# A change to a kernel

A Trainium2 kernel in raw Bass. Each change is traced through the code before it is run; then its result is given, and at the end why.

## The inputs

From the reference program:

~~~python
D_MODEL = 1024
BATCH = 1
SEQ = 512
DEPTH = 2
MIX_WIDTH = D_MODEL
CONV_WIDTH = MIX_WIDTH // 2
CONV_GROUPS = 8
CONV_K = 3
RET_HEADS = 4
RET_WIDTH = MIX_WIDTH - CONV_WIDTH
RET_HEAD_DIM = RET_WIDTH // RET_HEADS
CHUNK = 128
D_FF = 4 * D_MODEL
ROPE_BASE = 10000.0
EPS = 1e-6
N_MOD = 6
IN_SIZES = (CONV_WIDTH, CONV_WIDTH, CONV_WIDTH, RET_WIDTH, RET_WIDTH, RET_WIDTH, RET_WIDTH)
IN_COLS = sum(IN_SIZES)
IN_SPLITS = [int(s) for s in np.cumsum(IN_SIZES)[:-1]]
kernel_name = "hybrid_shortconv_retention_adaln_trunk"
_drawn_inputs = setup_inputs
def setup_inputs(seed: int = 0) -> dict:
    key = jax.random.key(seed)
    ks = jax.random.split(key, 14)
    f32 = jnp.float32
    x = jax.random.normal(ks[0], (BATCH, SEQ, D_MODEL), f32)
    c = jax.random.normal(ks[1], (BATCH, D_MODEL), f32)
    norm1_g = 1.0 + 0.05 * jax.random.normal(ks[2], (DEPTH, D_MODEL), f32)
    w_in = jax.random.normal(ks[3], (DEPTH, D_MODEL, IN_COLS), f32) * D_MODEL ** -0.5
    conv_w = jax.random.normal(ks[4], (DEPTH, CONV_K, CONV_WIDTH), f32) * CONV_K ** -0.5
    ret_norm_g = 1.0 + 0.05 * jax.random.normal(ks[5], (DEPTH, RET_WIDTH), f32)
    w_out = jax.random.normal(ks[6], (DEPTH, MIX_WIDTH, D_MODEL), f32) * MIX_WIDTH ** -0.5
    norm2_g = 1.0 + 0.05 * jax.random.normal(ks[7], (DEPTH, D_MODEL), f32)
    w_up = jax.random.normal(ks[8], (DEPTH, D_MODEL, D_FF), f32) * D_MODEL ** -0.5
    w_down = jax.random.normal(ks[9], (DEPTH, D_FF, D_MODEL), f32) * D_FF ** -0.5
    w_ada = jax.random.normal(ks[10], (DEPTH, D_MODEL, N_MOD * D_MODEL), f32) * (0.5 * D_MODEL ** -0.5)
    b_ada = 0.02 * jax.random.normal(ks[11], (DEPTH, N_MOD * D_MODEL), f32)
    final_g = 1.0 + 0.05 * jax.random.normal(ks[12], (D_MODEL,), f32)
    return {"x": x, "c": c, "norm1_g": norm1_g, "w_in": w_in, "conv_w": conv_w,
            "ret_norm_g": ret_norm_g, "w_out": w_out, "norm2_g": norm2_g,
            "w_up": w_up, "w_down": w_down, "w_ada": w_ada, "b_ada": b_ada,
            "final_g": final_g}
def setup_inputs(seed=0):
    import zlib
    import numpy as np
    out = dict(_drawn_inputs(seed))
    spreads = {}
    factors = {'ret_norm_g': 5.365}
    for name, (base, spread) in spreads.items():
        noise = np.random.default_rng([zlib.crc32(name.encode()), seed]).standard_normal(out[name].shape)
        drawn = base * np.exp(spread * noise) if base else spread * noise
        out[name] = __import__('jax').numpy.asarray(drawn.astype(out[name].dtype))
    for name, factor in factors.items():
        out[name] = (out[name] * factor).astype(out[name].dtype)
    return out
~~~

## The kernel

This version passes the check below. Parts that the changes do not touch are left out, as marked.

~~~python
from contextlib import ExitStack
import concourse.bass as bass
from concourse import mybir
P = 128
D = 1024
T = 512
DEPTH = 2
KT = D // P
HEADS = 4
EPS = 1e-6
SLOTS = 4
UNITS = 100
STEPS = UNITS // SLOTS
MODS = 6 * KT
TOKEN_TILES = T // P
HALVES = (slice(0, T // 2), slice(T // 2, T))
WHOLE = slice(0, T)
HALVES_D = (slice(0, D // 2), slice(D // 2, D))
# ... lines 19 to 21 left out
CHUNK = 4
# ... lines 23 to 35 left out
C_G1, C_G2, C_CONV, C_RET = 0, 8, 16, 28
PARAMS = 32
# ... lines 38 to 43 left out
def trunk(nc, xT, c_cols, weights, ada, params, bias, final_g, identity, tables, outT):
    with ExitStack() as ctx:
        def sb(name, shape, dt=F32):
            return ctx.enter_context(nc.sbuf_tensor(name, shape, dt))
        def sem(name):
            return ctx.enter_context(nc.semaphore(name))
        arena_at = -(-nc.sbuf_base // 32) * 32
        arena = sb("arena", [P, 16, D])
# ... lines 52 to 91 left out
        x = sb("x", [P, KT, T])
        h_hi = sb("h_hi", [P, KT, T], F32R)
        h_lo = sb("h_lo", [P, KT, T], F32R)
        w_raw = sb("w_raw", [P, SLOTS, D])
        w_hi = sb("w_hi", [P, SLOTS, D], F32R)
        w_lo = sb("w_lo", [P, SLOTS, D], F32R)
        ada_at = -(-nc.sbuf_base // 32) * 32
        ada_raw = sb("ada_raw", [P, SLOTS, D])
        s_hi = nc.alloc_sbuf_tensor_at("s_hi", [P, 4, T], F32R, offset=ada_at + 2 * D * 4)
        tab_at = -(-nc.sbuf_base // 32) * 32
        tab = sb("tab", [P, tables.shape[1]])
# ... lines 103 to 107 left out
        ident = sb("ident", [P, P])
        c_col = sb("c_col", [P, 2, KT])
        c_act = sb("c_act", [P, D])
        par = sb("par", [P, DEPTH * PARAMS])
        bia = sb("bia", [P, DEPTH * MODS])
        fin_g = sb("fin_g", [P, KT])
        mod = sb("mod", [P, MODS])
        ada_sum = sb("ada_sum", [P, 2])
# ... lines 116 to 121 stand in the diff
        eps = sb("eps", [P, 1])
        vsum = sb("vsum", [P, HEADS])
        ones = sb("ones", [P, P])
        mean_d = sb("mean_d", [P, 1])
        mean_e = sb("mean_e", [P, P], F32R)
        buf_a = sb("buf_a", [P, 2, T])
        buf_b = sb("buf_b", [P, 2, T])
        ring = [buf_a[:, 0, :], buf_a[:, 1, :], buf_b[:, 0, :], buf_b[:, 1, :]]
        ssum = sb("ssum", [P, T])
        std = sb("std", [P, TOKEN_TILES])
        rstd = sb("rstd", [P, TOKEN_TILES])
        z = sb("z", [P, T + 2])
        ps = ctx.enter_context(nc.psum_tensor("ps", [P, 8, T], F32))
# ... lines 135 to 137 left out
        STAT, RMS, O = 4, 5, 7
        OUT_BANK = ((6, 7, 0, 1), (2, 3, 6, 7))
        QK_BANK = (4, 5, 2, 3)
        LAST_BANK = ((0, 1, 2, 3, 6, 7, 0, 1), (2, 3, 6, 7, 2, 3, 6, 7))
        S1, S2, S3, S4 = range(4)
        T1, T2, T3, T4 = range(4)
        C11, M7, C12, C21 = range(4)
# ... lines 145 to 153 stand in the diff
        ada_in = [sem(f"ada_in{i}") for i in range(SLOTS)]
        consts = sem("consts")
        c_exp, c_step, c_ps, c_ready = sem("c_exp"), sem("c_step"), sem("c_ps"), sem("c_ready")
        w_hi_done = sem("w_hi_done")
        w_lo_done = sem("w_lo_done")
        pe_half = sem("pe_half")
        pe_unit = sem("pe_unit")
        ada_done = sem("ada_done")
        x_squared, x_added = sem("x_squared"), sem("x_added")
        sh_product, sh_summed, sh_ready = sem("sh_product"), sem("sh_summed"), sem("sh_ready")
        sc_summed = sem("sc_summed")
        mod_added = sem("mod_added")
        evac_act = sem("evac_act")
        evac_dve = sem("evac_dve")
        xs_hi, xs_lo = sem("xs_hi"), sem("xs_lo")
        sq_ready = sem("sq_ready")
        ssum_added = sem("ssum_added")
# ... lines 171 to 176 stand in the diff
        c2_added = sem("c2_added")
        s_raw, s_hi_done, s_split = sem("s_raw"), sem("s_hi_done"), sem("s_split")
        t_raw, t_hi_done, t_split = sem("t_raw"), sem("t_hi_done"), sem("t_split")
        rope_step = sem("rope_step")
        rope_done = sem("rope_done")
        v_ready, v_summed = sem("v_ready"), sem("v_summed")
        v_centered = sem("v_centered")
# ... lines 184 to 199 left out
        def _(sp):
            def load_weight(l, step, j, free=True):
                u = l * UNITS + step * SLOTS + (SLOTS + j)
                if free:
                    sp.wait_ge(w_lo_done, u + 1)
                sp.dma_start(w_raw[:, j, :], weights[bass.ds(below(u, DEPTH * UNITS), 1), :, :].rearrange("a p n -> p (a n)")
                             ).then_inc(w_in[j], 16)
            def load_ada(b, slot, since):
                sp.wait_ge(ada_done, b + (SLOTS - since + 1))
                sp.dma_start(ada_raw[:, slot, :],
                             ada[bass.ds(below(b + FIRST_MODS, DEPTH * MODS), 1), :, :].rearrange("a p n -> p (a n)")
                             ).then_inc(ada_in[slot], 16)
            def load_step(l, step, adas, b, since=SLOTS):
                for j in range(SLOTS):
                    load_weight(l, step, j)
                    for a in range(j * adas // SLOTS, (j + 1) * adas // SLOTS):
                        load_ada(b + a, a % since, since)
# ... lines 217 to 243 stand in the diff
                for j in range(SLOTS):
                    load_weight(l, 0, j, free=l > 0)
                if l < 1:
                    at = slice(HEADS * T, HEADS * T + 2 * T)
                    sp.dma_start(tab[:, at], tables[:, at]).then_inc(rope_in, 16)
                for j in range(SLOTS):
                    load_ada(b0 + j, j, SLOTS)
                at = slice(0, HEADS * T)
                sp.dma_start(tab[:, at], tables[:, at]).then_inc(decay_in, 16)
                load_step(l, 1, 4, b0 + 4)
                load_step(l, 2, 4, b0 + 8)
                with sp.Fori(0, HEADS) as i:
# ... lines 256 to 283 left out
            for half, at in enumerate(HALVES):
                for k in range(0, KT, 2):
                    sp.wait_ge(out_ready, half * KT + k + 2)
# ... lines 287 to 290 left out
        def _(pe):
# ... lines 292 to 297 left out
            def unit(u, j, bank, hi, lo, k0=0, first=True, last=True, high=w_hi, low=w_lo):
                pe.wait_ge(w_lo_done, u + (SLOTS + 1))
                for k in range(KT):
                    mm = three(bank, j, k, hi[:, k0 + k, :], lo[:, k0 + k, :], first and k == 0, last and k == KT - 1,
                               high=high, low=low)
                mm.then_inc(pe_unit, 1)
            def unit_half(j, bank, half, hi, lo, k0=0, first=True, last=True):
                for k in range(KT):
                    mm = three(bank, j, k, hi[:, k0 + k, :], lo[:, k0 + k, :], first and k == 0, last and k == KT - 1,
# ... lines 307 to 311 left out
            def mean_squares(n, half, added, tiles=2):
                pe.wait_ge(ssum_added, added + 2)
                for t in range(half * 2, half * 2 + tiles):
                    mm = nc.tensor.matmul(ps[:, STAT, t:t + 1], ssum[:, t * P:(t + 1) * P], mean_d[:],
                                          start=True, stop=True, skip_group_check=True)
                mm.then_inc(stat_ps, 1)
            def spread(n, half, at):
                pe.wait_ge(norm_r, n * 4 + half * 2)
                nc.tensor.matmul(ps[:, RMS, at], ones[:], ssum[:, at], start=True, stop=True).then_inc(rinv_ps, 1)
            def v_tile(k, t, units, start, last, own=False):
                a, b = units
                out = ps[:, t, a * P:b * P].rearrange("p (a n) -> p a n", n=P)
                hh, hl = h_hi[:, k, t * P:(t + 1) * P], h_lo[:, k, t * P:(t + 1) * P]
                high, low = (v_hi, v_lo) if own and b == 2 else (w_hi, w_lo)
                wh, wl = high[:, a:b, k * P:(k + 1) * P], low[:, a:b, k * P:(k + 1) * P]
                nc.tensor.matmul(out, hh, wh, start=start, stop=False, skip_group_check=True)
                nc.tensor.matmul(out, hh, wl, start=False, stop=False, skip_group_check=True)
                return nc.tensor.matmul(out, hl, wh, start=False, stop=last, skip_group_check=True)
            def v_end(k0, tiles, xs=None):
                for units in ((0, 2), (2, 4)):
                    for k in range(k0, KT):
                        if xs is not None and units[0] == 0:
                            pe.wait_ge(xs_lo, xs + (k + 1))
                        for t in tiles:
                            mm = v_tile(k, t, units, False, k == KT - 1, own=xs is not None)
# ... lines 337 to 339 left out
            def v_step(u, xs, n, added):
                for units in ((0, 2), (2, 4)):
                    for j in range(*units):
                        pe.wait_ge(w_lo_done, u + (j + SLOTS + 1))
                    for part in ([0, 1],) if units[0] == 0 else ([0], [1]):
                        for k in range(KT):
                            if units[0] == 0:
                                pe.wait_ge(xs_lo, xs + (k + 1))
                            for t in part:
                                mm = v_tile(k, t, units, units[0] == 0 and k == 0, k == KT - 1, own=True)
# ... lines 350 to 362 left out
            def first_step(u, xs, n, added):
# ... lines 364 to 387 left out
                for j in range(SLOTS):
                    for k in range(4, KT):
                        if j == 0:
                            pe.wait_ge(xs_lo, xs + (KT + k + 1))
                        mm = product(1, j, k)
                    mm.then_inc(pe_unit, 1)
            def down(u, u_split, evac, group):
                pe.wait_ge(xs_lo, u_split)
                for j in (2, 3):
# ... lines 397 to 399 left out
                    for m in range(2):
                        for k in range(CHUNK):
                            mm = three(2 * j + m, j, CHUNK * m + k, u_hi[:, CHUNK * group + k, :],
                                       u_lo[:, CHUNK * group + k, :], k == 0, k == CHUNK - 1)
                    mm.then_inc(pe_unit, 1)
            def down_half(j, half, evac):
                for m in (2 * j, 2 * j + 1):
                    bank = LAST_BANK[half][m]
# ... lines 408 to 411 left out
                    for k in range(CHUNK):
                        mm = three(bank, j, CHUNK * (m % 2) + k, u_hi[:, CHUNK + k, :], u_lo[:, CHUNK + k, :],
                                   k == 0, k == CHUNK - 1, HALVES[half])
                    if half and m % 2:
                        mm.then_inc(pe_unit, 1)
                    else:
                        mm.then_inc(pe_half, 1)
            def pair(u, l, p, evac):
                def product(bank, w_high, w_low, high, low, first=False):
                    out = ps[:, bank, HALVES[0]]
                    for k in range(4):
# ... lines 423 to 425 left out
                        mm = nc.tensor.matmul(out, wl, high(k), start=False, stop=k == 3, skip_group_check=True)
# ... lines 427 to 431 left out
                def mixed(bank, w_high, w_low, t, first=False):
                    return product(bank, w_high, w_low, lambda k: t_hi[:, t, k, :], lambda k: t_lo[:, t, k, :], first)
                pe.wait_ge(evac_act, evac)
                pe.wait_ge(c2_added, l * (2 * PAIRS) + p * 2 + 4)
                pe.wait_ge(w_lo_done, u + (SLOTS + 1))
# ... lines 437 to 446 left out
                pe.wait_ge(w_lo_done, u + (SLOTS + 2))
                mixed(C21, w_hi[:, 1, T:2 * T], w_lo[:, 1, T:2 * T], T4).then_inc(pair_ps, 1)
                pe.wait_ge(s_split, l * (4 * PAIRS) + p * 4 + 4)
                pe.wait_ge(pair_copied, l * (4 * PAIRS) + p * 4 + 4)
                product(C12, s_hi[:, S4, :], s_lo[:, S4, :], lambda k: h_hi[:, 4 + k, HALVES[1]],
                        lambda k: h_lo[:, 4 + k, HALVES[1]]).then_inc(pe_unit, 2)
            pe.sem_inc(pe_unit, SLOTS)
            pe.sem_inc(o_ps, 1)
            pe.wait_ge(consts, 1)
            for i in range(2):
# ... lines 457 to 473 stand in the diff
                for j in range(2 * SLOTS):
                    if j in (2, 3):
                        pe.wait_ge(v_centered, l * TOKEN_TILES + j)
                    elif j >= SLOTS:
                        pe.wait_ge(evac_act, ea + (EA_QK + j - SLOTS + 1))
                    early = l == 0 and j < 2
                    unit(u0 + (U_QK + j), j % SLOTS, QK_BANK[j % SLOTS], h_hi, h_lo,
                         high=v_hi if early else w_hi, low=v_lo if early else w_lo)
                with pe.Fori(0, HEADS) as h:
                    uh = u0 + h * SLOTS + U_HEAD
                    pe.wait_ge(evac_act, ea + h * 2 + (EA_HEAD - 1))
                    unit(uh, 0, 0, h_hi, h_lo)
# ... lines 486 to 488 left out
                    for jt in range(TOKEN_TILES - 1):
# ... lines 490 to 493 left out
                        for i, (k, q) in enumerate(((k_hi, q_hi), (k_hi, q_lo), (k_lo, q_hi))):
                            mm = nc.tensor.matmul(out, k[:, keys], q[:, queries], start=(i == 0), stop=(i == 2),
                                                  skip_group_check=True)
                        if jt != 2:
                            mm.then_inc(s_ps, 1)
                    nc.tensor.matmul(ps[:, S_BANK[3], S_COL[3]:S_COL[3] + P], k_last[:],
                                     qkT[:, bass.ds(h * 2, 1), 3 * P:T].rearrange("p a t -> p (a t)"),
                                     start=False, stop=True, skip_group_check=True).then_inc(s_ps, 1)
# ... lines 502 to 504 left out
                    for jt in range(TOKEN_TILES):
                        pe.wait_ge(s_ready, l * 16 + h * 4 + (jt + 1))
                        n = T - jt * P
                        mm = nc.tensor.matmul(ps[:, O, jt * P:T], v_cur[:, jt * P:(jt + 1) * P],
                                              s_T[:, S_AT[jt]:S_AT[jt] + n], start=(jt == 0), stop=(jt == 3),
                                              skip_group_check=True)
                    mm.then_inc(o_ps, 1)
# ... lines 512 to 518 left out
                for k0, k1 in ((0, 6), (6, KT)):
                    for j in range(SLOTS):
                        if k0 == 0:
                            pe.wait_ge(w_lo_done, u0 + (U_OUT + j + SLOTS + 1))
                        for k in range(k0, k1):
                            if j == 0:
                                pe.wait_ge(xs_lo, xs + (XS_Y + k + 1))
                            mm = three(j, j, k, y_hi[:, k, :], y_lo[:, k, :], k == 0, k == KT - 1)
# ... lines 527 to 572 left out
        def _(act):
# ... lines 574 to 585 left out
            def norm_root(n, half, tiles=2):
                act.wait_ge(stat_ps, n * 2 + half)
                t = slice(half * 2, half * 2 + 2) if tiles == 2 else slice(0, tiles)
                nc.scalar.activation(std[:, t], ps[:, STAT, t], ACT.Sqrt, bias=eps[:, 0:1]).then_inc(norm_std, 1)
            def high(n, which, half, k):
                shift = 2 * k if which == 0 else M_SH2 + k
                act.wait_ge(xr_ready, n * 16 + (half * KT + k - 7))
                nc.scalar.activation(h_hi[:, k, HALVES[half]], (xr_all[:, k, :] if which else ring[k % 4])[:, HALVES[half]],
                                     ACT.Identity,
                                     bias=mod[:, shift:shift + 1]).then_inc(xs_hi, 1)
            def square(added, s, xk, at=WHOLE):
                act.wait_ge(ssum_added, added + s + 1)
                nc.scalar.activation(buf_a[:, s % 2, at], xk, ACT.Square).then_inc(sq_ready, 1)
            def between(l, step, n, which, squares):
# ... lines 600 to 603 left out
                norm_root(n, 0)
                if which:
                    split_hi(l, step, 0)
                    split_hi(l, step, 1)
# ... lines 608 to 612 left out
                split_hi(l, step, 2)
# ... lines 614 to 616 left out
                split_hi(l, step, 3)
                norm_root(n, 1)
                for k in range(KT):
                    high(n, which, 1, k)
            act.sem_inc(std_ready, 1)
            act.wait_ge(c_in, 32)
            nc.scalar.activation(c_col[:, 1, :], c_col[:, 0, :], ACT.Exp, scale=-1.0).then_inc(c_exp, 1)
# ... lines 624 to 643 stand in the diff
                nc.scalar.activation(mod[:, 2 * k:2 * k + 1], sh_sum[:, k:k + 1], ACT.Identity,
                                     bias=bia[:, 2 * k:2 * k + 1]).then_inc(sh_ready, 1)
# ... lines 646 to 665 stand in the diff
                for j in range(SLOTS):
# ... lines 667 to 673 stand in the diff
                        nc.scalar.copy((w_hi if l else v_hi)[:, j, :], w_raw[:, j, :]).then_inc(w_hi_done, 1)
                    else:
                        split_hi(l, 0, j)
                if l > 0:
                    act.wait_ge(evac_dve, l * ED + 2)
                    for i in range(2):
                        nc.scalar.copy(ps[:, 6 + i, :], c_act[:, HALVES_D[i]]).then_inc(c_ready, 1)
                for i in range(2):
                    for j in range(SLOTS):
                        bank = QK_BANK[j]
                        pe_has(l, i * 4 + (U_QK + j))
                        act.wait_ge(rope_done, l * 8 + i * 4 + (j + 1))
                        nc.scalar.copy(buf_b[0:64, j % 2, :], ps[64:128, bank, :])
                        nc.scalar.copy(buf_b[64:128, j % 2, :], ps[0:64, bank, :])
                        nc.scalar.copy(buf_a[:, j % 2, :], ps[:, bank, :]).then_inc(evac_act, 1)
# ... lines 689 to 691 left out
                with act.Fori(0, HEADS) as h:
                    n = l * HEADS + h
                    pe_has(l, h * 4 + U_HEAD)
                    nc.scalar.activation(egr[:], ps[:, 0, :], ACT.Exp, scale=-1.0)
                    nc.scalar.copy(gr[:], ps[:, 0, :]).then_inc(evac_act, 1)
                    split_hi(l, h + 3, 0)
                    pe_has(l, h * 4 + (U_HEAD + 1))
                    nc.scalar.copy(cc, ps[:, 1, :]).then_inc(evac_act, 1)
# ... lines 700 to 702 left out
                    nc.scalar.activation(buf_a[:, 0, :], ps[:, O, :], ACT.Square).then_inc(osq_ready, 1)
                    act.wait_ge(osq_ready, n + 1)
                    nc.scalar.copy(osq_hi[:], buf_a[:, 0, :]).then_inc(osq_hi_done, 1)
                    split_hi(l, h + 3, 2)
                    act.wait_ge(var_ps, n + 1)
                    nc.scalar.activation(buf_a[:, 1, :], ps[:, STAT, :], ACT.Sqrt, bias=eps[:, 0:1]).then_inc(std_ready, 1)
# ... lines 709 to 711 left out
                    nc.scalar.copy(y_hi[:, bass.ds(h * 2, 1), :].rearrange("p a t -> p (a t)"), conv).then_inc(xs_hi, 1)
                    act.wait_ge(gate_step, n * 3 + 3)
                    nc.scalar.copy(y_hi[:, bass.ds(h * 2 + 1, 1), :].rearrange("p a t -> p (a t)"), buf_b[:, 1, :]
                                   ).then_inc(xs_hi, 1)
# ... lines 716 to 758 left out
                def pair_step(i, q):
                    p, step = i * 4 + q, i * 4 + (10 + q)
# ... lines 761 to 828 left out
        def _(dve):
# ... lines 830 to 835 left out
            def reduce_ada(use, slot, j, pair, by=c_act[:]):
# ... lines 837 to 839 left out
                nc.vector.tensor_tensor_reduce(out=ada_raw[:, slot, :], in0=ada_raw[:, slot, :], in1=by,
                                               scale=1.0, scalar=0.0, op0=ALU.mult, op1=ALU.add,
                                               accum_out=ada_sum[:, j:j + 1]).then_inc(ada_done, 1)
# ... lines 843 to 864 left out
            def norm_scale(n, half, tiles=2):
                t0 = half * 2 if tiles == 2 else 0
# ... lines 867 to 894 left out
            def between(l, step, xs, n, which, rest):
# ... lines 896 to 912 left out
                dve.wait_ge(w_lo_done, l * UNITS + (step * SLOTS + 2 * SLOTS + 2))
# ... lines 914 to 917 left out
            def final(half):
                at = HALVES[half]
                dve.wait_ge(fin_in, 16)
                dve.wait_ge(rinv_ps, 4 * DEPTH + half)
                for k in range(KT):
                    nc.vector.scalar_tensor_tensor(out=x[:, k, at], in0=x[:, k, at], scalar=fin_g[:, k:k + 1],
                                                   in1=rinv[:, at], op0=ALU.mult, op1=ALU.mult).then_inc(out_ready, 1)
            def qk_low(l, h):
                dve.wait_ge(qk_hi_done, l * HEADS + h + 1)
                nc.vector.tensor_tensor(q_lo[:], qkT[:, bass.ds(h * 2, 1), :].rearrange("p a t -> p (a t)"),
                                        q_hi[:].bitcast(F32), ALU.subtract)
                nc.vector.tensor_tensor(k_lo[:], qkT[:, bass.ds(h * 2 + 1, 1), :].rearrange("p a t -> p (a t)"),
                                        k_hi[:].bitcast(F32), ALU.subtract).then_inc(qk_split, 1)
            def center_v(l, i, t):
# ... lines 932 to 935 left out
                dve.wait_ge(v_centered, l * TOKEN_TILES + (i + 1))
                vp = ps[:, t, :].rearrange("p (h e) -> p h e", e=P)
                nc.vector.tensor_reduce(vsum[:], vp, AX_X, ALU.add).then_inc(v_summed, 1)
                dve.wait_ge(v_summed, l * TOKEN_TILES + (i + 1))
                nc.vector.scalar_tensor_tensor(
                    out=v_tok[:, :, t * P:(t + 1) * P], in0=vsum[:].unsqueeze(2).to_broadcast([P, HEADS, P]),
                    scalar=-1.0 / P, in1=vp, op0=ALU.mult, op1=ALU.add).then_inc(v_centered, 1)
            def residual(m, bank, gate_col, at=WHOLE):
# ... lines 944 to 950 stand in the diff
            dve.sem_inc(c2_added, 4)
            for s in (v_centered, o_read, conv_step):
                dve.sem_inc(s, 1)
            nc.vector.memset(eps[:], EPS)
            nc.vector.memset(z[:], 0.0)
            nc.vector.memset(mean_d[:], 1.0 / D)
            nc.vector.memset(ones[:], 1.0).then_inc(consts, 1)
            dve.wait_ge(c_exp, 1)
            nc.vector.tensor_scalar(c_col[:, 1, :], c_col[:, 1, :], 1.0, None, ALU.add).then_inc(c_step, 1)
            dve.wait_ge(c_step, 1)
            nc.vector.reciprocal(c_col[:, 1, :], c_col[:, 1, :]).then_inc(c_step, 1)
            dve.wait_ge(c_step, 2)
            nc.vector.tensor_tensor(c_col[:, 1, :], c_col[:, 0, :], c_col[:, 1, :], ALU.mult).then_inc(c_step, 1)
            dve.wait_ge(c_step, 3)
            for i in range(2):
                at = slice(i * TOKEN_TILES, (i + 1) * TOKEN_TILES)
                nc.vector.tensor_tensor(ada_raw[:, 0, HALVES_D[i]].rearrange("p (a b) -> p a b", b=P),
# ... lines 968 to 1035 stand in the diff
                    else:
                        split_lo(l, 0, j)
                for i in range(2):
                    center_v(l, i, 2 + i)
                    split_lo(l, 0, 2 + i)
                center_v(l, 2, 0)
                center_v(l, 3, 1)
                dve.wait_ge(c_ready, l * 2 + 2)
# ... lines 1044 to 1053 left out
                with dve.Fori(0, HEADS) as h:
                    n = l * HEADS + h
                    dve.wait_ge(decay_in, l * 16 + 16)
                    for jt in range(TOKEN_TILES):
# ... lines 1058 to 1074 left out
                    nc.vector.tensor_tensor(z[:, 2:T + 2], ps[:, 2, :], cc, ALU.mult).then_inc(evac_dve, 1)
# ... lines 1076 to 1129 left out
                def t_first():
# ... lines 1131 to 1135 left out
                    for k in range(4):
                        mm = nc.vector.scalar_tensor_tensor(out=t_of(T3, k), in0=xr_all[:, 4 + k, HALVES[1]],
# ... lines 1138 to 1140 left out
                def t_second():
                    for t, of, half, seen in ((T2, T1, 1, 2), (T4, T2, 0, 4)):
                        dve.wait_ge(t_raw, l * 5 + seen)
                        for k in range(4):
                            mm = nc.vector.scalar_tensor_tensor(out=t_of(t, k), in0=xr_all[:, 4 + k, HALVES[half]],
# ... lines 1146 to 1213 left out
                def pair_step(i, q):
                    p, step = i * 4 + q, i * 4 + (10 + q)
# ... lines 1216 to 1283 left out
                if l < DEPTH - 1:
                    for j in range(2):
                        dve.wait_ge(w_hi_done, l * UNITS + (25 * SLOTS + j + 1))
                        nc.vector.tensor_tensor(v_lo[:, j, :], w_raw[:, j, :], v_hi[:, j, :].bitcast(F32), ALU.subtract
                                                ).then_inc(w_lo_done, 1)
# ... lines 1289 to 1310 left out
        def _(pool):
            def clear_sum(n):
                pool.wait_ge(rinv_ps, n * 2 - 1)
                zero = z[:, 0:1].to_broadcast([P, T])
                nc.gpsimd.tensor_tensor(ssum[:], zero, zero, ALU.add).then_inc(ssum_clear, 1)
            def add_square(n, added, s, slot, at=WHOLE):
# ... lines 1317 to 1319 left out
                nc.gpsimd.tensor_tensor(ssum[:, at], ssum[:, at], buf_a[:, slot, at], ALU.add).then_inc(ssum_added, 1)
            def split_lo(l, step, j):
                pool.wait_ge(w_hi_done, l * UNITS + step * SLOTS + (SLOTS + j + 1))
                nc.gpsimd.tensor_tensor(w_lo[:, j, :], w_raw[:, j, :], w_hi[:, j, :].bitcast(F32), ALU.subtract
                                        ).then_inc(w_lo_done, 1)
            pool.sem_inc(ssum_added, 2)
            pool.sem_inc(rope_done, 2)
# ... lines 1327 to 1341 stand in the diff
            for l in range(DEPTH):
                def current(h, n, roped):
                    zero = z[:, 0:1].to_broadcast([P, T])
                    pool.wait_ge(rope_done, l * 8 + roped)
                    pool.wait_ge(o_ps, n + 1)
                    nc.gpsimd.tensor_tensor(k_last[:], qkT[:, bass.ds(h * 2 + 1, 1), 3 * P:T].rearrange("p a t -> p (a t)"),
                                            z[:, 0:1].to_broadcast([P, P]), ALU.add)
                    pool.wait_ge(v_centered, n + 2)
                    nc.gpsimd.tensor_tensor(v_cur[:], v_tok[:, bass.ds(h, 1), :].rearrange("p a t -> p (a t)"),
                                            zero, ALU.add).then_inc(cur_ready, 1)
                for j in range(2 * SLOTS):
                    a, b = buf_a[:, j % 2, :], buf_b[:, j % 2, :]
                    pool.wait_ge(evac_act, l * EA + (EA_QK + j + 1))
                    nc.gpsimd.tensor_tensor(a, a, cos, ALU.mult)
                    nc.gpsimd.tensor_tensor(b, b, sin, ALU.mult).then_inc(rope_step, 1)
                    pool.wait_ge(rope_step, l * 8 + (j + 1))
                    nc.gpsimd.tensor_tensor(qkT[:, j, :], a, b, ALU.add).then_inc(rope_done, 1)
# ... lines 1359 to 1363 left out
                for s in range(SQ_MIX):
                    if s == 8:
                        pool.wait_ge(w_lo_done, l * UNITS + (8 * SLOTS + 2 * SLOTS + 1))
# ... lines 1367 to 1379 left out
    half = P // 2
# ... lines 1381 to 1386 left out
    return np.ascontiguousarray(np.concatenate([p.astype(np.float32) for p in parts], axis=1))
# ... lines 1388 to 1390 left out
def weight_stream(w_in, w_out, w_up, w_down):
    import numpy as np
    units = []
    for l in range(DEPTH):
# ... lines 1395 to 1405 left out
        for c in range(1, CHUNKS + 1):
            below = [np.concatenate([down[m, CHUNK * (c - 1):CHUNK * c] for m in (2 * i, 2 * i + 1)]) for i in range(4)]
# ... lines 1408 to 1411 left out
    out = np.empty((len(units), P, KT, P), np.float32)
    for i, u in enumerate(units):
        out[i] = u.transpose(1, 0, 2)
    return out.reshape(len(units), P, D)
def kernel(x, c, norm1_g, w_in, conv_w, ret_norm_g, w_out, norm2_g, w_up, w_down, w_ada, b_ada, final_g):
    import numpy as np
    import concourse.bacc as bacc
    from concourse.bass_utils import run_bass_kernel_spmd
    cols = lambda a: np.asarray(a).reshape(-1, P).T
    params = []
    for l in range(DEPTH):
        params += [cols(norm1_g[l]), cols(norm2_g[l]),
                   np.asarray(conv_w[l]).reshape(3, HEADS, P).transpose(2, 1, 0).reshape(P, 12), cols(ret_norm_g[l])]
# ... lines 1425 to 1431 stand in the diff
        "params": np.concatenate(params, axis=1),
        "bias": cols(b_ada)[:, mods],
        "final_g": cols(final_g),
        "identity": np.eye(P, dtype=np.float32),
        "tables": shape_tables(),
    }
    arrays = {k: np.ascontiguousarray(v) for k, v in arrays.items()}
# ... lines 1439 to 1444 left out
    return np.ascontiguousarray(result.results[0]["outT"].reshape(D, T).T).reshape(1, T, D)
~~~

## The check

Each version is built for the chip and then run in the instruction-level simulator with its race detector on. The run must end, and the outputs must be finite and agree with the reference within bounds. A version can fail by a data race, a semaphore race, a deadlock, NaN or inf, wrong values, a read of memory that it has not written, or a refusal by the build. The simulator fills memory that was never written with NaN and refuses most reads of bytes that still belong to an earlier tile.

## Change 1, to the kernel above

~~~diff
--- before.py
+++ after.py
@@ -116,6 +116,7 @@
         sh_sum = sb("sh_sum", [P, KT])
         sc_sum = sb("sc_sum", [P, KT])
         sc_bias = sb("sc_bias", [P, KT])
+        sc_gain = sb("sc_gain", [P, KT])
         warm = sb("warm", [P, 1])
         gm = sb("gm", [P, 2, KT])
         sh_step = sb("sh_step", [P, 4])
@@ -145,9 +146,16 @@
         rinv = ps[:, RMS, :]
         c_row = ps[:, 6:8, :].rearrange("p a t -> p (a t)")
         squared = [ps[:, i, :] for i in range(4)]
-        xr = ps[:, STAT, :]
+        pair_banks = ps[:, STAT:RMS + 1, :].rearrange("p a t -> p (a t)")
+        first_rinv_all = pair_banks[:, T // 2:T // 2 + T]
+        first_rinv_at = [first_rinv_all[:, at] for at in HALVES]
+        first_stats = [pair_banks[:, 0:2], pair_banks[:, T + T // 2:T + T // 2 + 2]]
+        xr = ps[:, STAT:RMS + 1, :].rearrange("p a (h t) -> p (a h) t", h=2)[:, ::3, :]
+        xr_first = buf_a[:, 0, :]
+        def halved(a):
+            return a.rearrange("p (h t) -> p h t", h=2)
         c_in, par_in, fin_in, rope_in, decay_in = sem("c_in"), sem("par_in"), sem("fin_in"), sem("rope_in"), sem("decay_in")
-        x_in = [sem(f"x_in{i}") for i in range(2)]
+        x_in = [sem(f"x_in{i}") for i in range(4)]
         sh_in = [sem(f"sh_in{i}") for i in range(KT)]
         sc_in = [sem(f"sc_in{i}") for i in range(KT)]
         w_in = [sem(f"w_in{i}") for i in range(SLOTS)]
@@ -171,6 +179,8 @@
         ssum_clear = sem("ssum_clear")
         stat_ps, norm_std, norm_r, rinv_ps = sem("stat_ps"), sem("norm_std"), sem("norm_r"), sem("rinv_ps")
         gm_ready = sem("gm_ready")
+        first_stat, first_std, first_r, first_rinv = sem("first_stat"), sem("first_std"), sem("first_r"), sem("first_rinv")
+        first_xr, first_lo = sem("first_xr"), sem("first_lo")
         xr_ready = sem("xr_ready")
         pair_ps = sem("pair_ps")
         pair_copied = sem("pair_copied")
@@ -217,27 +227,31 @@
             sp.dma_start(c_col[:, 0, :], c_cols).then_inc(c_in, 16)
             sp.dma_start(ident[:], identity).then_inc(c_in, 16)
             def load_x(i):
-                sp.dma_start(x[:, 4 * i:4 * i + 4, :], xT[4 * i:4 * i + 4, :, :].rearrange("k p t -> p k t")
-                             ).then_inc(x_in[i], 16)
+                sp.dma_start(x[:, 2 * i:2 * i + 2, :], xT[:, 2 * i:2 * i + 2, :]).then_inc(x_in[i], 16)
             def load_shift(k):
                 sp.dma_start(arena[:, 2 * k, :], ada[2 * k, :, :]).then_inc(sh_in[k], 16)
             def load_scale(k):
                 sp.dma_start(arena[:, 2 * k + 1, :], ada[2 * k + 1, :, :]).then_inc(sc_in[k], 16)
-            load_x(0)
-            sp.dma_start(bia[:], bias).then_inc(par_in, 16)
-            sp.dma_start(par[:], params).then_inc(par_in, 16)
-            load_x(1)
+            def load_first(j):
+                sp.dma_start(w_raw[:, j, :], weights[j, :, :]).then_inc(w_in[j], 16)
+            for i in range(4):
+                load_x(i)
+                if i == 1:
+                    sp.dma_start(bia[:], bias).then_inc(par_in, 16)
+                    sp.dma_start(par[:], params).then_inc(par_in, 16)
             load_scale(0)
             load_shift(0)
-            for j in range(SLOTS):
-                sp.dma_start(w_raw[:, j, :], weights[j, :, :]).then_inc(w_in[j], 16)
-                if j == 1:
-                    load_scale(1)
-            for k in range(1, KT):
+            load_first(0)
+            load_first(1)
+            load_scale(1)
+            load_shift(1)
+            load_first(2)
+            load_first(3)
+            for k in range(2, KT):
+                load_scale(k)
                 load_shift(k)
-                if k + 1 < KT:
-                    load_scale(k + 1)
             sp.dma_start(fin_g[:], final_g).then_inc(fin_in, 16)
+            sp.wait_ge(first_lo, 2)
             sp.wait_ge(w_lo_done, 2 * SLOTS)
             for l in range(DEPTH):
                 b0 = l * MODS
@@ -457,17 +471,33 @@
                 pe.wait_ge(c_step, 4 + i)
                 nc.tensor.matmul(ps[:, 6 + i, :], ones[:], ada_raw[:, 0, i * T:(i + 1) * T], start=True, stop=True
                                  ).then_inc(c_ps, 1)
-            pe.wait_ge(x_added, KT - 1)
-            mean_squares(0, 0, 0, TOKEN_TILES)
-            spread(0, 1, WHOLE)
+            for half in range(2):
+                pe.wait_ge(x_added, KT - 1 + 2 * half)
+                for i in range(2):
+                    t = 2 * half + i
+                    mm = nc.tensor.matmul(first_stats[half][:, i:i + 1], ssum[:, t * P:(t + 1) * P], mean_d[:],
+                                          start=True, stop=True, skip_group_check=True)
+                mm.then_inc(stat_ps if half else first_stat, 1)
+            for half in range(2):
+                pe.wait_ge(norm_r if half else first_r, 2)
+                nc.tensor.matmul(first_rinv_at[half], ones[:], ssum[:, HALVES[half]], start=True, stop=True,
+                                 skip_group_check=True).then_inc(rinv_ps if half else first_rinv, 1)
             pe.wait_ge(c_ready, 2)
             pe.wait_ge(mean_ready, 1)
+            pe.wait_ge(first_lo, 2)
+            for t in range(TOKEN_TILES):
+                if t % 2 == 0:
+                    pe.wait_ge(xs_lo, t // 2 + 1)
+                v_tile(0, t, (0, 2), True, False)
+            pe.wait_ge(xs_lo, 4)
+            for t in range(TOKEN_TILES):
+                v_tile(1, t, (0, 2), False, False)
             pe.wait_ge(w_lo_done, 2 * SLOTS)
             for k in range(KT):
                 pe.wait_ge(xs_lo, 2 * k + 2)
                 if k < KT - 1:
                     for t in range(TOKEN_TILES):
-                        v_tile(k, t, (0, SLOTS), k == 0, False)
+                        v_tile(k, t, (2 if k < 2 else 0, SLOTS), False, False)
             v_end(KT - 1, range(TOKEN_TILES))
             for l in range(DEPTH):
                 u0, ea, ed, xs = l * UNITS, l * EA, l * ED, l * XS
@@ -624,20 +654,26 @@
             act.wait_ge(consts, 1)
             nc.scalar.activation(warm[:], eps[:], ACT.Sqrt)
             nc.scalar.activation(mean_e[:], ones[:], ACT.Copy, scale=1.0 / P).then_inc(mean_ready, 1)
-            for m in range(KT):
-                act.wait_ge(x_in[m // 4], 16)
+            def first_square(m, at=WHOLE):
+                nc.scalar.activation((squared[m % 4] if m else ssum)[:, at], x[:, m, at], ACT.Square).then_inc(x_squared, 1)
+            for m in range(KT - 2):
+                act.wait_ge(x_in[m // 2], 16)
                 if m >= 4:
                     act.wait_ge(x_added, max(m - 4, 1))
-                nc.scalar.activation(squared[m % 4] if m else ssum[:], x[:, m, :], ACT.Square).then_inc(x_squared, 1)
-                if m == 3:
-                    for i in range(2):
-                        act.wait_ge(c_ps, i + 1)
-                        nc.scalar.copy(c_act[:, HALVES_D[i]], ps[:, 6 + i, :]).then_inc(c_ready, 1)
+                first_square(m)
+            act.wait_ge(x_in[3], 16)
+            act.wait_ge(x_added, 3)
+            for at in HALVES:
+                for m in (KT - 2, KT - 1):
+                    first_square(m, at)
+            for i in range(2):
+                act.wait_ge(c_ps, i + 1)
+                nc.scalar.copy(c_act[:, HALVES_D[i]], ps[:, 6 + i, :]).then_inc(c_ready, 1)
             def first_split(j):
                 act.wait_ge(w_in[j], 16)
                 nc.scalar.copy(w_hi[:, j, :], w_raw[:, j, :]).then_inc(w_hi_done, 1)
             def first_shift(k):
-                act.wait_ge(sh_product, k)
+                act.wait_ge(sh_product, k + 1)
                 nc.scalar.activation(arena[:, 2 * k, :], arena[:, 2 * k, :], ACT.Identity,
                                      accum_out=sh_sum[:, k:k + 1]).then_inc(sh_summed, 1)
                 act.wait_ge(sh_summed, k + 1)
@@ -646,20 +682,31 @@
             def first_high(k):
                 act.wait_ge(xr_ready, k + 1)
                 act.wait_ge(sh_ready, k + 1)
-                nc.scalar.activation(h_hi[:, k, :], xr, ACT.Identity, bias=mod[:, 2 * k:2 * k + 1]
+                nc.scalar.activation(halved(h_hi[:, k, :]), xr, ACT.Identity, bias=mod[:, 2 * k:2 * k + 1]
                                      ).then_inc(xs_hi, 2)
+            def first_gain(k):
+                act.wait_ge(sc_summed, k + 3)
+                nc.scalar.activation(gm[:, 0, k:k + 1], sc_sum[:, k:k + 1], ACT.Identity, bias=sc_gain[:, k:k + 1],
+                                     scale=par[:, C_G1 + k:C_G1 + k + 1]).then_inc(gm_ready, 1)
             act.wait_ge(par_in, 32)
+            for half in range(2):
+                act.wait_ge(stat_ps if half else first_stat, 1)
+                nc.scalar.activation(std[:, 2 * half:2 * half + 2], first_stats[half], ACT.Sqrt, bias=eps[:, 0:1]
+                                     ).then_inc(norm_std if half else first_std, 1)
             first_split(0)
+            first_shift(0)
             first_split(1)
-            norm_root(0, 1, TOKEN_TILES)
-            act.wait_ge(norm_r, 1)
-            for t in range(TOKEN_TILES):
-                diag = nc.scalar.activation(ssum[:, t * P:(t + 1) * P], ident[:], ACT.Copy, scale=rstd[:, t:t + 1])
-            diag.then_inc(norm_r, 1)
+            act.wait_ge(sh_ready, 1)
+            for half, at in enumerate(HALVES):
+                act.wait_ge(xr_ready if half else first_xr, 1)
+                nc.scalar.activation(h_hi[:, 0, at], xr_first[:, at], ACT.Identity, bias=mod[:, 0:1]).then_inc(xs_hi, 1)
+            first_gain(1)
             first_split(2)
+            first_shift(1)
+            first_high(1)
             first_split(3)
-            first_high(0)
-            for k in range(1, KT):
+            for k in range(2, KT):
+                first_gain(k)
                 first_shift(k)
                 first_high(k)
             for l in range(DEPTH):
@@ -667,7 +714,7 @@
                     if j < 2:
                         act.wait_ge(w_in[j], l * (STEPS * 16) + 32)
                         if l == 0:
-                            act.wait_ge(sc_summed, 7)
+                            act.wait_ge(sc_summed, 8)
                             act.wait_ge(sh_summed, 7)
                         else:
                             act.wait_ge(pe_unit, l * U_LAST + (SLOTS + j + 1))
@@ -944,7 +991,7 @@
                 xm = x[:, bass.ds(m, 1), at].rearrange("p a t -> p (a t)")
                 nc.vector.scalar_tensor_tensor(out=xm, in0=ps[:, bank, at], scalar=mod[:, bass.ds(m + gate_col, 1)],
                                                in1=xm, op0=ALU.mult, op1=ALU.add).then_inc(evac_dve, 1)
-            dve.sem_inc(w_lo_done, SLOTS)
+            dve.sem_inc(w_lo_done, SLOTS + 2)
             dve.sem_inc(ada_done, SLOTS)
             dve.sem_inc(evac_dve, 2)
             dve.sem_inc(mod_added, KT)
@@ -968,68 +1015,88 @@
                                         ident[:].unsqueeze(1).to_broadcast([P, KT // 2, P]),
                                         c_col[:, 1, at].unsqueeze(2).to_broadcast([P, KT // 2, P]), ALU.mult
                                         ).then_inc(c_step, 1)
-            for m in range(1, KT):
-                if m == 4:
-                    dve.wait_ge(par_in, 32)
-                    nc.vector.tensor_scalar(sc_bias[:], bia[:, 1:2 * KT:2], 1.0, None, ALU.add).then_inc(sc_summed, 1)
+            for m in range(1, KT - 2):
                 dve.wait_ge(x_squared, m + 1)
                 if m > 1:
                     dve.wait_ge(x_added, m - 1)
                 nc.vector.tensor_tensor(ssum[:], ssum[:], squared[m % 4], ALU.add
                                         ).then_inc(x_added, 1)
-            dve.wait_ge(c_ready, 2)
+            for half, at in enumerate(HALVES):
+                for i in range(2):
+                    dve.wait_ge(x_squared, KT - 1 + 2 * half + i)
+                    dve.wait_ge(x_added, KT - 3 + 2 * half + i)
+                    nc.vector.tensor_tensor(ssum[:, at], ssum[:, at], squared[2 + i][:, at], ALU.add
+                                            ).then_inc(x_added, 1)
             def first_scale(k):
                 dve.wait_ge(sc_in[k], 16)
                 nc.vector.tensor_tensor_reduce(out=arena[:, 2 * k + 1, :], in0=arena[:, 2 * k + 1, :], in1=c_row,
                                                scale=1.0, scalar=0.0, op0=ALU.mult, op1=ALU.add,
                                                accum_out=sc_sum[:, k:k + 1]).then_inc(sc_summed, 1)
-            def first_gain(k):
-                dve.wait_ge(sc_summed, k + 2)
-                nc.vector.tensor_scalar(gm[:, 0, k:k + 1], sc_sum[:, k:k + 1], sc_bias[:, k:k + 1],
-                                        par[:, C_G1 + k:C_G1 + k + 1], ALU.add, ALU.mult).then_inc(gm_ready, 1)
+            def first_diag(half):
+                step = norm_r if half else first_r
+                t0 = 2 * half
+                dve.wait_ge(norm_std if half else first_std, 1)
+                nc.vector.reciprocal(rstd[:, t0:t0 + 2], std[:, t0:t0 + 2]).then_inc(step, 1)
+                dve.wait_ge(step, 1)
+                nc.vector.tensor_tensor(ssum[:, HALVES[half]].rearrange("p (a b) -> p a b", b=P),
+                                        ident[:].unsqueeze(1).to_broadcast([P, 2, P]),
+                                        rstd[:, t0:t0 + 2].unsqueeze(2).to_broadcast([P, 2, P]), ALU.mult
+                                        ).then_inc(step, 1)
+            def first_split(j, done):
+                dve.wait_ge(w_hi_done, j + 1)
+                nc.vector.tensor_tensor(w_lo[:, j, :], w_raw[:, j, :], w_hi[:, j, :].bitcast(F32), ALU.subtract
+                                        ).then_inc(done, 1)
             def first_product(k):
-                if k == 0:
-                    dve.wait_ge(rinv_ps, 1)
-                else:
+                if k > 1:
                     dve.wait_ge(xs_lo, 2 * k)
                 dve.wait_ge(gm_ready, k + 1)
-                nc.vector.scalar_tensor_tensor(out=xr, in0=x[:, k, :], scalar=gm[:, 0, k:k + 1],
-                                               in1=rinv, op0=ALU.mult, op1=ALU.mult).then_inc(xr_ready, 1)
+                nc.vector.scalar_tensor_tensor(out=xr, in0=halved(x[:, k, :]), scalar=gm[:, 0, k:k + 1],
+                                               in1=halved(first_rinv_all), op0=ALU.mult, op1=ALU.mult
+                                               ).then_inc(xr_ready, 1)
             def first_low(k):
                 dve.wait_ge(xs_hi, 2 * k + 2)
-                nc.vector.scalar_tensor_tensor(out=h_lo[:, k, :], in0=xr, scalar=mod[:, 2 * k:2 * k + 1],
-                                               in1=h_hi[:, k, :].bitcast(F32), op0=ALU.add, op1=ALU.subtract
+                nc.vector.scalar_tensor_tensor(out=halved(h_lo[:, k, :]), in0=xr, scalar=mod[:, 2 * k:2 * k + 1],
+                                               in1=halved(h_hi[:, k, :].bitcast(F32)), op0=ALU.add, op1=ALU.subtract
                                                ).then_inc(xs_lo, 2)
-            def first_split(j):
-                dve.wait_ge(w_hi_done, j + 1)
-                nc.vector.tensor_tensor(w_lo[:, j, :], w_raw[:, j, :], w_hi[:, j, :].bitcast(F32), ALU.subtract
-                                        ).then_inc(w_lo_done, 1)
+            dve.wait_ge(par_in, 32)
+            nc.vector.tensor_scalar(sc_bias[:], bia[:, 1:2 * KT:2], 1.0, None, ALU.add).then_inc(sc_summed, 1)
+            dve.wait_ge(sc_summed, 1)
+            nc.vector.tensor_tensor(sc_gain[:], sc_bias[:], par[:, C_G1:C_G1 + KT], ALU.mult).then_inc(sc_summed, 1)
+            dve.wait_ge(c_ps, 2)
             first_scale(0)
-            first_gain(0)
-            dve.wait_ge(sh_in[0], 16)
-            nc.vector.tensor_tensor_reduce(out=arena[:, 0, :], in0=arena[:, 0, :], in1=c_row,
-                                           scale=1.0, scalar=0.0, op0=ALU.mult, op1=ALU.add,
-                                           accum_out=sh_sum[:, 0:1]).then_inc(sh_summed, 1)
-            dve.wait_ge(norm_std, 1)
-            nc.vector.reciprocal(rstd[:], std[:]).then_inc(norm_r, 1)
-            dve.wait_ge(sh_summed, 1)
-            nc.vector.tensor_scalar(mod[:, 0:1], sh_sum[:, 0:1], bia[:, 0:1], None, ALU.add).then_inc(sh_ready, 1)
+            first_diag(0)
+            first_diag(1)
+            dve.wait_ge(sc_summed, 3)
+            nc.vector.tensor_scalar(gm[:, 0, 0:1], sc_sum[:, 0:1], sc_bias[:, 0:1], par[:, C_G1:C_G1 + 1],
+                                    ALU.add, ALU.mult).then_inc(gm_ready, 1)
+            dve.wait_ge(gm_ready, 1)
+            for half, at in enumerate(HALVES):
+                dve.wait_ge(rinv_ps if half else first_rinv, 1)
+                nc.vector.scalar_tensor_tensor(out=xr_first[:, at], in0=x[:, 0, at], scalar=gm[:, 0, 0:1],
+                                               in1=first_rinv_at[half], op0=ALU.mult, op1=ALU.mult
+                                               ).then_inc(xr_ready if half else first_xr, 1)
             first_scale(1)
-            first_gain(1)
-            first_split(2)
-            first_product(0)
-            first_low(0)
-            for k in range(1, KT):
+            for half, at in enumerate(HALVES):
+                dve.wait_ge(xs_hi, half + 1)
+                nc.vector.scalar_tensor_tensor(out=h_lo[:, 0, at], in0=xr_first[:, at], scalar=mod[:, 0:1],
+                                               in1=h_hi[:, 0, at].bitcast(F32), op0=ALU.add, op1=ALU.subtract
+                                               ).then_inc(xs_lo, 1)
+            first_split(1, first_lo)
+            first_product(1)
+            first_split(2, w_lo_done)
+            first_low(1)
+            first_scale(2)
+            first_split(3, w_lo_done)
+            for k in range(2, KT):
                 first_product(k)
                 if k + 1 < KT:
                     first_scale(k + 1)
-                    first_gain(k + 1)
                 first_low(k)
             for l in range(DEPTH):
                 for j in range(2):
                     if l == 0:
                         dve.wait_ge(sh_summed, 8)
-                        dve.wait_ge(sc_summed, 9)
+                        dve.wait_ge(sc_summed, 10)
                         dve.wait_ge(w_hi_done, SLOTS + j + 1)
                         nc.vector.tensor_tensor(v_lo[:, j, :], w_raw[:, j, :], v_hi[:, j, :].bitcast(F32), ALU.subtract
                                                 ).then_inc(w_lo_done, 1)
@@ -1327,15 +1394,14 @@
             def first_split(j):
                 pool.wait_ge(w_hi_done, j + 1)
                 nc.gpsimd.tensor_tensor(w_lo[:, j, :], w_raw[:, j, :], w_hi[:, j, :].bitcast(F32), ALU.subtract
-                                        ).then_inc(w_lo_done, 1)
+                                        ).then_inc(first_lo, 1)
             def first_shift(k):
                 pool.wait_ge(sh_in[k], 16)
                 nc.gpsimd.tensor_tensor(arena[:, 2 * k, :], arena[:, 2 * k, :], c_act[:], ALU.mult
                                         ).then_inc(sh_product, 1)
+            pool.wait_ge(c_ready, 2)
+            first_shift(0)
             first_split(0)
-            first_split(1)
-            first_split(3)
-            pool.wait_ge(c_ready, 2)
             for k in range(1, KT):
                 first_shift(k)
             pool.wait_ge(rope_in, 16)
@@ -1425,7 +1491,7 @@
     mods = [half * KT + k for k in range(KT) for half in range(2)] + list(range(2 * KT, MODS))
     mods = [l * MODS + m for l in range(DEPTH) for m in mods]
     arrays = {
-        "xT": np.asarray(x)[0].T.reshape(KT, P, T),
+        "xT": np.asarray(x)[0].T.reshape(KT, P, T).transpose(1, 0, 2),
         "c_cols": cols(c),
         "weights": weight_stream(*(np.asarray(w) for w in (w_in, w_out, w_up, w_down))),
         "ada": np.asarray(w_ada).transpose(0, 2, 1).reshape(DEPTH * MODS, P, D)[mods],
~~~

### Trace

1. Hunks in order.
- `sc_gain` [P, KT] is added to SBUF.
- Views of PSUM banks 4 and 5 are redrawn (`first_rinv_at`, `first_stats`, `xr`), `xr_first` is `buf_a[:, 0, :]`, and `x_in` grows to four.
- Semaphores `first_stat`, `first_std`, `first_r`, `first_rinv`, `first_xr` and `first_lo` are added.
- SP loads are reordered and `x` arrives in four pieces. SP also waits `first_lo` 2.
- PE gets statistics and spread per half, and early v tiles for units 0 and 1.
- ACT gets halved squares 6 and 7, later `c_act` copies, gains and shift 0.
- The ACT wait on `sc_summed` goes from 7 to 8.
- DVE's initial `w_lo_done` is 6, and its prologue is rewritten.
- Pool keeps split 0 and shifts 1 to 7, and gains shift 0.
- The host transposes `xT`.

2. PSUM geometry. `pair_banks` has 1024 columns.
- `first_rinv_at[0]` is 256..511, bank 4. `first_rinv_at[1]` is 512..767, bank 5 columns 0..255.
- `first_stats` are bank 4 columns 0..1 and bank 5 columns 256..257.
- `xr` takes quarters 0 and 3: bank 4 columns 0..255 and bank 5 columns 256..511. It is disjoint from rinv.
- It overlaps the statistics, but `first_product(1)` comes after both `first_std` and `norm_std`. The tensor operands of `first_product(1)` are all [P, 2, 256].

3. Loads. The new `xT` is [P, KT, T], so `xT[:, 2*i:2*i+2, :]` matches `x[:, 2*i:2*i+2, :]`. Squares 0..5 wait `x_in[m // 2]`, indices 0..2, and squares 6 and 7 wait `x_in[3]`. The DRAM declaration is left out.

4. Square counts. `x_squared` reaches 6 after m=5, then 7 and 8 for half 0, and 9 and 10 for half 1. `x_added` reaches 5, then 7, then 9. PE waits 7 and 9. ACT waits `x_added` 3 before rewriting banks 2 and 3, and their m=2 and m=3 values are consumed by then. Values and counts agree.

5. Are banks 2 and 3 kept apart between ACT and DVE? ACT issues square(6, half 0), square(7, half 0), square(6, half 1), square(7, half 1) with no wait between them. DVE, after `x_squared` 7, reads `squared[2][:, at]` columns 0..255. Nothing makes ACT's third square, which writes bank 2 columns 256..511, wait for `x_added` 6. The bytes differ, but bank and all four quadrants are the same. The PSUM page of the Trainium skill counts a ScalarE write against a VectorE read at disjoint columns of one bank as a collision. Before the change, whole-bank squares rotated over four banks: ACT's m=4 used bank 0, and m=5 waited `x_added` 1. This place stays open as a bank conflict.

6. Banks 6 and 7. The removed line is `dve.wait_ge(c_ready, 2)`, replaced by `dve.wait_ge(c_ps, 2)`. `c_ps` 2 proves PE wrote `c_row`, so the data is valid. But ACT's `nc.scalar.copy(c_act[:, HALVES_D[i]], ps[:, 6 + i, :])` now follows the last squares, while DVE enters `first_scale(0)`, reading both banks, after its last add. Neither waits for the other. Reads against reads are no byte race, but the same skill page includes them among collisions.

7. Statistics and spread. DVE's `first_diag(0)` overwrites `ssum` half 0 only after `first_std`, which follows PE's read of it. PE may still read half 1, which is disjoint. `first_r` and `norm_r` each reach 2. PE's second spread writes bank 5 while DVE may read bank 4 only. `norm_std` orders ACT's bank 5 read before that spread. These close.

8. Gains and shifts. `sc_summed` is 1 for bias, 2 for gain, then k+3 for scale k. ACT waits k+3 for gain k, and the later waits 8 and 10 mean scales 5 and 7, as 7 and 9 did. `sc_sum*g + sc_bias*g` equals the old product. `gm_ready` 1 is DVE's; ACT's second increment needs scale 1, issued after DVE passed that wait. Shift 0 now gives `sh_product` 1, `sh_summed` 1 and `sh_ready` 1. Shift 7 gives 8.

9. k=0 uses `xr_first` in SBUF. `first_xr` and `xr_ready` 1 guard ACT's halves, and `xs_hi` 1 and 2 guard DVE's lows. k=1 writes PSUM `xr` and needs no `xs_lo` wait, since the buffers differ. For k=2, `xs_lo` 4 closes reuse; for k=7 it is 14. Each two-input DVE instruction has at most one PSUM tensor input.

10. Weights. `w_lo_done` starts at 6 and splits 2 and 3 make 8. Splits 0 (Pool) and 1 (DVE) make `first_lo` 2, and both are required by every wait on it. SP waits for both sums before reloading `w_raw`. Later thresholds keep their total.

11. PE v tiles. k=0, units 0 and 1 use `start=True` in banks 0..3, clearing each whole bank's bits. Units 2 and 3 then arrive at columns 256..511 with `start=False`, finding clear bits and overwriting. k=1 is likewise skipped for units 0 and 1 by `2 if k < 2 else 0`. PE has passed `x_added` 9, so the squares are consumed.

12. Deadlock walk. Pool needs `c_ready` 2, which needs PE's `c_ps`, which needs DVE's early `c_step`. ACT's gain 1 needs DVE's scale 1, issued before DVE waits for `xs_hi`. DVE's split 2 needs ACT's split 2, which needs only gain 1 and `w_in[2]`. Split 3 follows ACT's high 1, which needs product 1 and shift 1. For k=2, scale 2 precedes gain 2. No cycle appears.

13. Does the kernel otherwise respect banks? Score block jt=2 withholds its `s_ps` increment until jt=3 has been issued, and `OUT_BANK` gives the two halves separate banks. That pattern fits a bank rule being observed, though it shows PE against readers, not ACT against DVE.

14. Weighing. Arithmetic, counts, progress and initialisation hold. Two unordered ACT/DVE pairings remain: square half 1 writing banks 2 and 3 against DVE's half 0 reads, met first, and the `c_row` reads against the `c_act` copies. The forecast is a bank conflict at the halved squares. The doubt is whether the detector applies the rule to ACT and DVE at disjoint columns.

Verdict before the run: it fails with a data race (chance of passing: 45 in 100).

### Result

The version failed with a data race.

~~~text
PsumBankConflict: PSUM bank conflict (core 0): DVE READ(ps) and the earlier Activation WRITE(ps) both use PSUM bank 2, partitions 0-31, and nothing orders them: the earlier instruction is Activation instruction #12 and engine DVE is only synchronized with Activation instructions through #10.
Prior Instruction I-5483 : ACT Activation out=[dt.float32@ps_set+1280:[[4096, 128], [1, 256]]] in=[dt.float32@x_set+3328:[[4096, 128], [1, 256]], 0, 1, 0] func=ActivationFunctionType.Square  update:S[x_squared]++1
Current Instruction I-7452 : DVE TensorTensor wait:S[x_added]>=5 out=[dt.float32@ssum_set:[[512, 128], [1, 256]]] in=[dt.float32@ssum_set:[[512, 128], [1, 256]], dt.float32@ps_set+1024:[[4096, 128], [1, 256]]] op=AluOpType.add  update:S[x_added]++1
~~~

## Trying a fix

Step 5 found this: Activation instruction #12 is the half-1 Square into bank 2, and DVE's half-0 add, synchronized only through #10, reads that bank. Half 1 needs banks 0 and 1 after `x_added` 4 and 5. Step 6's `c_row` overlap needs `c_ready` 2 back.

~~~diff
--- before.py
+++ after.py
@@ -655,6 +655,7 @@
             nc.scalar.activation(warm[:], eps[:], ACT.Sqrt)
             nc.scalar.activation(mean_e[:], ones[:], ACT.Copy, scale=1.0 / P).then_inc(mean_ready, 1)
-            def first_square(m, at=WHOLE):
-                nc.scalar.activation((squared[m % 4] if m else ssum)[:, at], x[:, m, at], ACT.Square).then_inc(x_squared, 1)
+            def first_square(m, at=WHOLE, half=0):
+                nc.scalar.activation((squared[(m + 2 * half) % 4] if m else ssum)[:, at], x[:, m, at], ACT.Square
+                                     ).then_inc(x_squared, 1)
             for m in range(KT - 2):
                 act.wait_ge(x_in[m // 2], 16)
@@ -664,7 +665,8 @@
             act.wait_ge(x_in[3], 16)
             act.wait_ge(x_added, 3)
-            for at in HALVES:
-                for m in (KT - 2, KT - 1):
-                    first_square(m, at)
+            for half, at in enumerate(HALVES):
+                for i in range(2):
+                    act.wait_ge(x_added, 3 + half * (1 + i))
+                    first_square(KT - 2 + i, at, half)
             for i in range(2):
                 act.wait_ge(c_ps, i + 1)
@@ -1026,5 +1028,5 @@
                     dve.wait_ge(x_squared, KT - 1 + 2 * half + i)
                     dve.wait_ge(x_added, KT - 3 + 2 * half + i)
-                    nc.vector.tensor_tensor(ssum[:, at], ssum[:, at], squared[2 + i][:, at], ALU.add
+                    nc.vector.tensor_tensor(ssum[:, at], ssum[:, at], squared[(2 + 2 * half + i) % 4][:, at], ALU.add
                                             ).then_inc(x_added, 1)
             def first_scale(k):
@@ -1063,5 +1065,5 @@
             dve.wait_ge(sc_summed, 1)
             nc.vector.tensor_tensor(sc_gain[:], sc_bias[:], par[:, C_G1:C_G1 + KT], ALU.mult).then_inc(sc_summed, 1)
-            dve.wait_ge(c_ps, 2)
+            dve.wait_ge(c_ready, 2)
             first_scale(0)
             first_diag(0)
~~~

Half 0 stays in banks 2 and 3; half 1 goes to banks 0 and 1 only after adds 4 and 5 have read them, and DVE's reads use the same rotation. No increment changes. `c_ready` 2 needs only the squares and PE's `c_ps`, so no cycle appears: adds 4 and 5 do not need half 1. The remaining risk is a fault later in the rewritten prologue or in its left-out neighbours; the printed orders of banks 4 and 5 hold. Chance of passing: 85 in 100.

The patched version passed the check.

The run confirms that the conflict in banks 2 and 3 is gone; the patched version was not run on a chip. "Half 1 needs banks 0 and 1" is false: waits for `x_added` 6 and 7 would order the old banks. The patch cures the fault and keeps the halved squares. It gives up DVE's start of `first_scale(0)` beside the `c_act` copies; no run tested that hunk alone.

## Why change 1 failed

The deciding rule is in the message and in the Trainium skill's page on PSUM: two engines may not use one bank and quadrant unordered, even at disjoint columns. Before the change each square in PSUM took a whole bank, and where that bank had held an earlier square, the wait on `x_added` had covered its addition. The page measured a ScalarE write against a VectorE read raising `PSUM_COLLISION` when they overlap, and colliding reads mostly getting wrong data, so a chip can be harmed (this kernel: not run).

The trace in hindsight. The forecast was right, by the right cause: step 5 named the engines, bank 2 and the missing order.

Step 13 is false: "`OUT_BANK` gives the two halves separate banks". The tuples are (6, 7, 0, 1) and (2, 3, 6, 7), so banks 6 and 7 serve both halves; only equal positions differ. Its score-block remark also leans on left-out lines, and neither carried the verdict.

The result settles step 14's doubt: the checker applies the bank rule to ACT and DVE at disjoint columns. Step 6's second pairing, the `c_act` copies against `first_scale(0)` in banks 6 and 7, was not reached. The patched version does not have it, because `dve.wait_ge(c_ready, 2)` replaces the `c_ps` wait. Whether the checker would report that pair of reads is not run.

To carry over. When whole-bank PSUM work is split into column halves, check that the writer's next half does not enter a bank whose earlier half another engine may still be reading in the same quadrant; disjoint columns do not separate them.
